# A change to a kernel

A Trainium2 kernel in raw Bass. Each change is traced through the code before it is run; then its result is given, and at the end why.

## The inputs

From the reference program:

~~~python
D_MODEL = 2048
BATCH = 1
SEQ = 256
DEPTH = 2
N_MIXERS = 2
N_HEADS = 16
HEAD_DIM = D_MODEL // N_HEADS
D_FF = 4 * D_MODEL
CONV_WIDTH = 3
Q_BLOCK = 128
N_ATTN_LAYERS = (DEPTH + 1) // 2
N_CONV_LAYERS = DEPTH // 2
N_MOD = 6
DEEPNORM_ALPHA = (2.0 * DEPTH) ** 0.25
DEEPNORM_BETA = (8.0 * DEPTH) ** -0.25
LN_EPS = 1e-5
MOD_INIT_SCALE = 0.1
kernel_name = "hybrid_stickbreak_shortconv_deepnorm_adaln"
_drawn_inputs = setup_inputs
def setup_inputs(seed: int = 0) -> dict:
    key = jax.random.key(seed)
    ks = jax.random.split(key, 20)
    d, f = D_MODEL, D_FF
    nrm = jax.random.normal
    x = nrm(ks[0], (BATCH, SEQ, d), jnp.float32)
    c = nrm(ks[1], (BATCH, d), jnp.float32)
    mod_w = nrm(ks[2], (DEPTH, d, N_MOD * d), jnp.float32) * (d ** -0.5) * MOD_INIT_SCALE
    mod_b = nrm(ks[3], (DEPTH, N_MOD * d), jnp.float32) * 0.01
    ln_g = 1.0 + 0.02 * nrm(ks[4], (DEPTH, 2, d), jnp.float32)
    ln_b = 0.02 * nrm(ks[5], (DEPTH, 2, d), jnp.float32)
    v_col_scale = jnp.concatenate([jnp.ones((2 * d,), jnp.float32),
                                   jnp.full((d,), DEEPNORM_BETA, jnp.float32)])
    attn_w_qkv = nrm(ks[6], (N_ATTN_LAYERS, d, 3 * d), jnp.float32) * (d ** -0.5) * v_col_scale
    attn_w_o = nrm(ks[7], (N_ATTN_LAYERS, d, d), jnp.float32) * (d ** -0.5) * DEEPNORM_BETA
    conv_w_in = nrm(ks[8], (N_CONV_LAYERS, d, 3 * d), jnp.float32) * (d ** -0.5)
    conv_w = nrm(ks[9], (N_CONV_LAYERS, CONV_WIDTH, d), jnp.float32) * (CONV_WIDTH ** -0.5)
    conv_b = nrm(ks[10], (N_CONV_LAYERS, d), jnp.float32) * 0.01
    conv_w_out = nrm(ks[11], (N_CONV_LAYERS, d, d), jnp.float32) * (d ** -0.5) * DEEPNORM_BETA
    mlp_w1 = nrm(ks[12], (DEPTH, d, f), jnp.float32) * (d ** -0.5) * DEEPNORM_BETA
    mlp_b1 = nrm(ks[13], (DEPTH, f), jnp.float32) * 0.01
    mlp_w2 = nrm(ks[14], (DEPTH, f, d), jnp.float32) * (f ** -0.5) * DEEPNORM_BETA
    mlp_b2 = nrm(ks[15], (DEPTH, d), jnp.float32) * 0.01
    return {"x": x, "c": c, "mod_w": mod_w, "mod_b": mod_b, "ln_g": ln_g, "ln_b": ln_b,
            "attn_w_qkv": attn_w_qkv, "attn_w_o": attn_w_o,
            "conv_w_in": conv_w_in, "conv_w": conv_w, "conv_b": conv_b, "conv_w_out": conv_w_out,
            "mlp_w1": mlp_w1, "mlp_b1": mlp_b1, "mlp_w2": mlp_w2, "mlp_b2": mlp_b2}
def setup_inputs(seed=0):
    import zlib
    import numpy as np
    out = dict(_drawn_inputs(seed))
    spreads = {}
    factors = {'mod_b': 5.646, 'conv_b': 8.0, 'mlp_b1': 8.0, 'mlp_b2': 5.372}
    for name, (base, spread) in spreads.items():
        noise = np.random.default_rng([zlib.crc32(name.encode()), seed]).standard_normal(out[name].shape)
        drawn = base * np.exp(spread * noise) if base else spread * noise
        out[name] = __import__('jax').numpy.asarray(drawn.astype(out[name].dtype))
    for name, factor in factors.items():
        out[name] = (out[name] * factor).astype(out[name].dtype)
    return out
~~~

## The kernel

This version passes the check below. Parts that the changes do not touch are left out, as marked.

~~~python
from contextlib import ExitStack
import numpy as np
import concourse.bass as bass
from concourse import mybir
F32 = mybir.dt.float32
F32R = mybir.dt.float32r
ALU = mybir.AluOpType
ACT = mybir.ActivationFunctionType
ds = bass.ds
P = 128
CREDIT_RAW = 8
CREDIT_SPLIT = 4
CREDIT_BANKS = 2
CREDIT_STAGE = 2
SHIFT_M, SCALE_M, GATE_M, SHIFT_F, SCALE_F, GATE_F = range(6)
def build_trunk(nc, x, c, mod_w, mod_b, ln_g, ln_b, attn_w_qkv, attn_w_o,
                conv_w_in, conv_w, conv_b, conv_w_out, mlp_w1, mlp_b1, mlp_w2, mlp_b2, out):
    _, T, D = x.shape
    DEPTH = mod_w.shape[0]
    FF = mlp_w1.shape[2]
    KT = D // P
    TT = T // P
    HEADS = KT
    GC = 512
    GT = GC // P
    NCH = 8
    CK = KT // NCH
    NG = D // GC
    FC = FF // D
    SLOTS = 4
    ALPHA = (2.0 * DEPTH) ** 0.25
# ... lines 32 to 34 left out
    W_QK = 0
    W_V = W_QK + 2 * NG
    W_O = W_V + NG
    W_MLP = [W_O + NG, 0]
# ... lines 39 to 43 left out
    S_MLP = [0, S_CONV + 2 * NG]
    OPEN = 2
# ... lines 46 to 52 left out
    M_ATTN = 0
    M_MLP = [4 * NG, 0]
    M_CONV = M_MLP[0] + 2 * NG * FC
    M_MLP[1] = M_CONV + 4 * NG
    MODT = 6 * KT
    STRIP_ATTN = 3 * KT // (4 * NG)
# ... lines 59 to 61 left out
    STRIP_MAX = max(STRIP_ATTN, STRIP_W1, STRIP_W2, STRIP_CONV) * P
    SUBS = 4
    SK = KT // SUBS
    V_C, V_MODB, V_LNG = 0, KT, KT + DEPTH * MODT
    V_LNB = V_LNG + 2 * DEPTH * KT
# ... lines 67 to 72 left out
    with ctx:
        def sb(name, shape, dt=F32):
            return ctx.enter_context(nc.sbuf_tensor(name, shape, dt))
        def sem(name):
            return ctx.enter_context(nc.semaphore(name))
        with ExitStack() as early:
            q_t = early.enter_context(nc.sbuf_tensor("q_t", [P, KT, T], F32))
            k_t = early.enter_context(nc.sbuf_tensor("k_t", [P, KT, T], F32))
            v_tok = early.enter_context(nc.sbuf_tensor("v_tok", [P, TT, D], F32))
# ... lines 82 to 86 left out
        h_high = sb("h_high", [P, KT, T], F32R)
        h_low = sb("h_low", [P, KT, T], F32R)
        raw = sb("raw", [P, NCH, CK, GC])
        w_high = sb("w_high", [P, SLOTS, CK, GC], F32R)
        w_low = sb("w_low", [P, SLOTS, CK, GC], F32R)
        mod_raw = sb("mod_raw", [P, SUBS, SK, STRIP_MAX])
        mod_acc = sb("mod_acc", [P, 2, 2, GC])
        stage = sb("stage", [P, 2, GT, T])
        gated = sb("gated", [P, GT, T + 2])
        ZC = T + P
        sig_rows = stage[:, :, :, :].rearrange("p a g t -> p (a g t)")
        soft = [sig_rows[:, i * ZC:(i + 1) * ZC] for i in range(2)]
        sp = [sig_rows[:, (2 + i) * ZC:(3 + i) * ZC] for i in range(3)]
        probs = sb("probs", [P, 3, ZC])
        vrow = sig_rows[:, 0:5 * P].rearrange("p (b n) -> p b n", b=5)
        ln_pair = probs[:, :, :].rearrange("p a z -> p (a z)")
# ... lines 103 to 111 left out
        ones = sb("ones", [P, 1])
        neg_ones = sb("neg_ones", [P, P])
        neg_tri = sb("neg_tri", [P, P])
        zeros = sb("zeros", [P, T])
        pivot_of = sb("pivot_of", [P, P])
        ln_tmp = sb("ln_tmp", [P, 6, T])
        var_t, root_t, new_t, piv_t, off_t, off2_t = (ln_tmp[:, i, :] for i in range(6))
        GATE1, SC1, A_, B_, RES_A, RES_B = range(6)
# ... lines 120 to 125 stand in the diff
        raw_in = [sem(f"raw_in{j}") for j in range(NCH)]
        mod_in = [sem(f"mod_in{r}") for r in range(SUBS)]
        raw_used = sem("raw_used")
        high_done = sem("high_done")
        chunk_mult = sem("chunk_mult")
# ... lines 131 to 145 left out
        att_z, att_act, att_l = sem("att_z"), sem("att_act"), sem("att_l")
        att_sp, att_spm, att_cum = sem("att_sp"), sem("att_spm"), sem("att_cum")
        att_a, att_am, att_o = sem("att_a"), sem("att_am"), sem("att_o")
        att_hi, att_lo = sem("att_hi"), sem("att_lo")
        conv_step = sem("conv_step")
        conv_c = sem("conv_c")
        mod_comb = sem("mod_comb")
# ... lines 153 to 180 left out
        def _(sp_):
            mod_units = mod_rows[0].rearrange("p k (u n) -> p k u n", n=D)
            for r in range(QUARTERS):
                for n in range(QC):
# ... lines 185 to 187 left out
                    if n < QM:
                        j, part = n // 2, 1 - n % 2
# ... lines 190 to 194 left out
            def load_sub(strip, r):
                m, layer, tiles, t0 = strip
                sp_.wait_ge(mod_chain, m * KT + (MC0 - KT + SK * (r + 1)))
                sp_.dma_start(mod_raw[:, r, :, 0:tiles * P],
                              mod_rows[layer][:, SK * r:SK * (r + 1), ds(t0 * P, tiles * P)]
                              ).then_inc(mod_in[r], 16)
            def load_group(w, rows, k0, col, strip=None):
                for j in range(NCH):
                    sp_.wait_ge(raw_used, w * NCH + (PRE * NCH + j + 1))
# ... lines 204 to 217 left out
            def load_mlp(layer):
                w0, m0 = W_MLP[layer], M_MLP[layer]
# ... lines 220 to 247 left out
        def _(pool):
            pool.memset(ident[:], 0.0).then_inc(consts, 1)
            pool.memset(neg_tri[:], -1.0).then_inc(consts, 1)
            pool.memset(neg_ones[:], -1.0).then_inc(consts, 1)
            pool.memset(mean_of[:], 1.0 / D).then_inc(consts, 1)
            pool.memset(ones[:], 1.0).then_inc(consts, 1)
            pool.memset(zeros[:], 0.0).then_inc(consts, 1)
            pool.memset(gated[:, :, 0:2], 0.0).then_inc(consts, 1)
            pool.memset(pivot_of[:], 1.0 / (D - GC)).then_inc(consts, 1)
# ... lines 257 to 265 left out
            for s in range(HEADS + 2):
                if s < HEADS:
                    pool.wait_ge(att_sp, s + 1)
                    causal(sp[s % 3], att_spm)
                if s >= 2:
                    pool.wait_ge(att_a, s - 1)
                    causal(probs[:, (s - 2) % 3, :], att_am)
            n_coef = [0]
            def step(ins):
                n_coef[0] += 1
                ins.then_inc(coefs, 1)
# ... lines 277 to 281 left out
            def sum_squares(n):
                for b in range(NG - 1):
                    pool.wait_ge(ln_sq, 7 * n + b + 1)
                    s = stage[:, b % 2]
                    for a in range(2):
                        if b == 0 and a == 0:
                            continue
                        first = b == 0
                        if not first:
                            pool.wait_ge(ln_q, 5 * n + 2 * b + a - 1)
                        pool.tensor_tensor(q_pair, s[:, 0:2] if first else q_pair, s[:, 2 * a:2 * a + 2],
                                           ALU.add).then_inc(ln_q, 1)
            def coefficients(n):
# ... lines 295 to 301 left out
                step(pool.tensor_scalar(k[:, SC1], mod[:, sc:sc + KT], 1.0, 1.0, ALU.add, ALU.mult))
                step(pool.tensor_tensor(k[:, A_], k[:, SC1], g, ALU.mult))
                step(pool.tensor_tensor(k[:, B_], k[:, SC1], b, ALU.mult))
                step(pool.tensor_tensor(k[:, B_], k[:, B_], mod[:, sh:sh + KT], ALU.add))
                step(pool.tensor_scalar(k[:, RES_A], g, ALPHA, 0.0, ALU.mult, ALU.add))
                step(pool.tensor_scalar(k[:, RES_B], b, ALPHA, 0.0, ALU.mult, ALU.add))
            def residual(n):
                for m in range(KT):
                    pool.wait_ge(ln_x, n * KT + m + 1)
                    pool.tensor_scalar(res[:, m, :], y[:, m, :], coef[:, n, RES_A, m:m + 1],
                                       coef[:, n, RES_B, m:m + 1], ALU.mult, ALU.add).then_inc(res_done, 1)
                    if n % 2 == 0:
# ... lines 314 to 316 left out
                        pool.tensor_scalar(y[:, m, :], zeros[:], vec[:, b2:b2 + 1], 1.0, ALU.add, ALU.mult
                                           ).then_inc(y_init, 1)
            gate_need = [KT // STRIP_ATTN + 1, M_CONV - NG, M_CONV, M_MLP[1] + NG * FC]
            need = [M_MLP[0], M_CONV, M_MLP[1]]
            for n in range(2 * DEPTH):
                pool.wait_ge(mod_done, MD0 + gate_need[n])
                gate_coefficient(n)
                sum_squares(n)
                if n < 2 * DEPTH - 1:
                    pool.wait_ge(mod_done, MD0 + need[n])
                    coefficients(n)
# ... lines 328 to 334 stand in the diff
        def _(act):
            batches = [
                [c.rearrange("b (k p) -> (b k) p", p=P), mod_b[0].rearrange("(k p) -> k p", p=P)],
                [mod_b[1].rearrange("(k p) -> k p", p=P)],
                [ln_g.rearrange("i j (k p) -> (i j k) p", p=P), ln_b.rearrange("i j (k p) -> (i j k) p", p=P)],
# ... lines 340 to 343 left out
            for b, parts in enumerate(batches):
                row = 0
                for part in parts:
                    n = part.shape[0]
                    act.dma_start(vrow[row:row + n, b, :], part).then_inc(small_in, 16)
# ... lines 349 to 353 left out
            act.activation(vec[:, 0:V_CW], bank[7][:, 0:V_CW], ACT.Copy).then_inc(turned_out, 1)
            act.activation(vec[:, V_CW:V_ALL], bank[6][:, 0:V_ALL - V_CW], ACT.Copy).then_inc(turned_out, 1)
            act.wait_ge(turned_out, 1)
            act.activation(cond[:, 0, :], vec[:, V_C:V_C + KT], ACT.Exp, scale=-1.0).then_inc(cond_act, 1)
            for b in range(TT * NG):
                t, g = b // NG, b % NG
                act.wait_ge(turned, 5 + b + 1)
                act.activation(res[:, GT * g:GT * (g + 1), t * P:(t + 1) * P],
                               bank[b % 4][:, :].rearrange("p (k t) -> p k t", k=GT), ACT.Copy,
                               scale=ALPHA).then_inc(turned_out, 1)
            def high(w, j):
                act.wait_ge(raw_in[j], (w + PRE) * 16 + 16)
                act.wait_ge(chunk_mult, w * NCH + (j + 1))
                act.activation(w_high[:, j % SLOTS], raw[:, j], ACT.Copy).then_inc(high_done, 1)
            def highs(w):
                for j in range(SLOTS, NCH):
                    high(w, j)
                for j in range(SLOTS):
                    high(w + 1, j)
                act.wait_ge(chunk_mult, w * NCH + (CREDIT_SPLIT + NCH))
            def make_h(n):
                act.wait_ge(coefs, COEF_DONE[n - 1])
                for m0, m1 in BLOCKS:
# ... lines 377 to 381 left out
                    for m in range(m0, m1):
                        ins = act.activation(stage_tiles(m, m + 1)[:, 0, :], y[:, m, :], ACT.Identity,
                                             scale=coef[:, n - 1, A_, m:m + 1], bias=coef[:, n - 1, B_, m:m + 1])
                        ins.then_inc(h_act, 1)
                    act.wait_ge(h_act, n * KT + m1)
                    act.activation(h_high[:, m0:m1, :], stage_tiles(m0, m1), ACT.Copy).then_inc(h_high_done, m1 - m0)
            act.wait_ge(turned_out, 2 + TT * NG)
            with act.Fori(0, QUARTERS // 2) as i:
                for q in range(2):
                    for n in range(QW):
                        at = q * QC + QM + n
                        act.wait_ge(raw_in[at % NCH], i * (16 * 2 * QC // NCH) + 16 * (at // NCH + 1))
                        act.wait_ge(chunk_mult, i * (2 * QW) + (q * QW + n + 1))
                        act.activation(w_high[:, n % SLOTS], raw[:, at % NCH], ACT.Copy).then_inc(high_done, 1)
                    act.wait_ge(cond_dve, i * 2 + (q + 4))
                    for m in range(GT):
                        t = i * (2 * GT) + (q * GT + m)
                        act.activation(stage[:, q, m, :], res[:, ds(t, 1), :].rearrange("p k t -> p (k t)"),
                                       ACT.Identity, scale=coef0[:, ds(t, 1)], bias=mod[:, ds(t, 1)]
                                       ).then_inc(h_act, 1)
                    act.wait_ge(h_act, i * (2 * GT) + (q + 1) * GT)
                    act.activation(h_high[:, ds(i * (2 * GT) + q * GT, GT), :], stage[:, q], ACT.Copy
                                   ).then_inc(h_high_done, GT)
            for j in range(SLOTS):
                high(OPEN, j)
            act.wait_ge(chunk_mult, OPEN * NCH + CREDIT_SPLIT)
            def empty(w, par, dst, scale=1.0, inc=banks_free):
                act.activation(dst(0), bank[2 * par][:, :], ACT.Copy, scale=scale)
                act.activation(dst(1), bank[2 * par + 1][:, :], ACT.Copy, scale=scale).then_inc(banks_free, 1)
            def to_tiles(t, g):
                return lambda b: t[:, ds(g * GT + 2 * b, 2), :].rearrange("p k t -> p (k t)")
            for g in range(OPEN):
                empty(None, g, to_tiles(q_t, g), ZSCALE)
            for g in range(OPEN, NG):
                highs(W_QK + g)
                empty(None, g % 2, to_tiles(q_t, g), ZSCALE)
            with act.Fori(0, NG // 2) as i:
# ... lines 419 to 445 stand in the diff
                        highs(w0 + g)
                        act.wait_ge(ln_t, n * KT + GT * (g + 1))
                        act.nop().then_inc(banks_free, 1)
                        continue
                    for j in range(SLOTS, NCH):
                        high(w0 + g, j)
# ... lines 452 to 459 left out
                    if n < 2 * DEPTH - 1:
                        for j in range(SLOTS):
                            high(w0 + g + 1, j)
# ... lines 463 to 471 left out
                act.activation(root_t, var_t, ACT.Ln).then_inc(ln_root, 1)
                act.wait_ge(ln_root, 2 * n + 1)
                act.activation(root_t, root_t, ACT.Exp, scale=-0.5).then_inc(ln_root, 1)
                if n < 2 * DEPTH - 1:
                    make_h(n + 1)
            def hidden_group(layer, f, g, par):
# ... lines 478 to 481 left out
                for m in range(GT):
                    ins = act.activation(stage[:, par, m, :], bank[2 * par + m // 2][:, T * (m % 2):T * (m % 2 + 1)],
                                         ACT.Relu, bias=vec[:, ds(f * KT + g * GT + (b1 + m), 1)])
                ins.then_inc(banks_free, 1)
# ... lines 486 to 488 left out
                act.activation(hid_high[:, ds(g * GT, GT), :], stage[:, par], ACT.Copy).then_inc(hidden_high, 1)
# ... lines 490 to 521 left out
            def rows_out(b):
                act.wait_ge(out_t, TT * b + 1)
                act.activation(tok[:, 0, b * GC:(b + 1) * GC], bank[(TT * b) % 4][:, :], ACT.Copy
                               ).then_inc(out_c, 1)
            for b in range(NG):
# ... lines 527 to 530 left out
                for m in range(GT * b, GT * (b + 1)):
                    act.wait_ge(ln_x, n * KT + m + 1)
                    act.activation(stage[:, b % 2, m % GT, :], y[:, m, :], ACT.Identity,
                                   scale=vec[:, V_LNG + n * KT + m:V_LNG + n * KT + m + 1],
                                   bias=vec[:, V_LNB + n * KT + m:V_LNB + n * KT + m + 1]
# ... lines 536 to 540 left out
        def _(dve):
            dve.nop().then_inc(raw_used, CREDIT_RAW)
            dve.nop().then_inc(post_done, CREDIT_STAGE)
            dve.wait_ge(cond_act, 1)
            dve.tensor_scalar(cond[:, 0, :], cond[:, 0, :], 1.0, None, ALU.add).then_inc(cond_dve, 1)
            dve.wait_ge(cond_dve, 1)
            dve.reciprocal(cond[:, 0, :], cond[:, 0, :]).then_inc(cond_dve, 1)
            dve.wait_ge(cond_dve, 2)
# ... lines 549 to 556 stand in the diff
                    dve.wait_ge(mod_chain, m * KT + (MC0 + k - 1))
                    dve.scalar_tensor_tensor(out=acc, in0=rows, scalar=cond[:, 1, k:k + 1], in1=acc,
                                             op0=ALU.mult, op1=ALU.add).then_inc(mod_chain, 1)
            def add_sub(m, r, tiles):
# ... lines 561 to 570 stand in the diff
                                  ALU.add).then_inc(mod_done, 1)
            with dve.Fori(0, QUARTERS // 2) as i:
                for q in range(2):
                    r = i * 2 + q
                    for n in range(QM):
                        at = q * QC + n
                        j, part = n // 2, n % 2
                        dve.wait_ge(raw_in[at % NCH], i * (16 * 2 * QC // NCH) + 16 * (at // NCH + 1))
                        for k in range(CK):
                            acc = mod_acc[:, k, part, :]
                            rows = raw[:, at % NCH, k, :]
                            c1 = cond[:, 1, CK * j + k:CK * j + k + 1]
                            if j == 0:
                                ins = dve.tensor_scalar(acc, rows, c1, None, ALU.mult)
                            else:
# ... lines 586 to 589 left out
                                ins = dve.scalar_tensor_tensor(out=acc, in0=rows, scalar=c1, in1=acc,
                                                               op0=ALU.mult, op1=ALU.add)
                            ins.then_inc(mod_chain if k == 0 else raw_used, 1)
                    dve.wait_ge(mod_chain, i * (2 * QM) + (q + 1) * QM)
                    dve.wait_ge(raw_used, i * (2 * QC) + (CREDIT_RAW + q * QC + QM))
                    dve.tensor_tensor(mod_acc[:, 0], mod_acc[:, 0], mod_acc[:, 1], ALU.add).then_inc(mod_comb, 1)
                    for n in range(QW):
                        at = q * QC + QM + n
                        dve.wait_ge(high_done, i * (2 * QW) + (q * QW + n + 1))
                        dve.tensor_tensor(w_low[:, n % SLOTS], raw[:, at % NCH], w_high[:, n % SLOTS].bitcast(F32),
                                          ALU.subtract).then_inc(raw_used, 1)
                    dve.wait_ge(mod_sums, r + 1)
                    for part, unit in ((0, SCALE_M), (1, SHIFT_M)):
                        dve.tensor_tensor(mod[:, ds(r * GT + unit * KT, GT)], mod_ps[:, GT * part:GT * (part + 1)],
                                          vec[:, ds(r * GT + (V_MODB + unit * KT), GT)], ALU.add
                                          ).then_inc(mod_done, 1)
                    dve.wait_ge(mod_done, i * 4 + 2 * (q + 1))
                    dve.tensor_scalar(coef0[:, ds(r * GT, GT)], mod[:, ds(r * GT + SCALE_M * KT, GT)], 1.0,
                                      1.0 / ALPHA, ALU.add, ALU.mult).then_inc(cond_dve, 1)
                    dve.wait_ge(h_high_done, i * (2 * GT) + (q + 1) * GT)
                    hs = ds(i * (2 * GT) + q * GT, GT)
                    dve.tensor_tensor(h_low[:, hs, :], stage[:, q], h_high[:, hs, :].bitcast(F32), ALU.subtract
                                      ).then_inc(h_done, GT)
            def low(w, j):
                dve.wait_ge(high_done, w * NCH + (j + 1))
                dve.tensor_tensor(w_low[:, j % SLOTS], raw[:, j], w_high[:, j % SLOTS].bitcast(F32),
                                  ALU.subtract).then_inc(raw_used, 1)
            def lows(w, strip=None, between=None, last=False):
                for j in range(SLOTS, NCH):
                    low(w, j)
                    if strip:
                        add_sub(strip[0], j - SLOTS, strip[1])
                if between:
                    between()
                for j in range(0 if last else SLOTS):
                    low(w + 1, j)
                    if strip and j == 0:
                        combine(*strip)
            def low_h(n, m0, m1):
                dve.wait_ge(h_high_done, n * KT + m1)
                dve.tensor_tensor(h_low[:, m0:m1, :], stage_tiles(m0, m1), h_high[:, m0:m1, :].bitcast(F32),
# ... lines 631 to 661 stand in the diff
                dve.scalar_tensor_tensor(out=var_t, in0=var_ps[:, 0:T], scalar=EPS, in1=off2_t, op0=ALU.add,
                                         op1=ALU.subtract).then_inc(ln_rs, 1)
                dve.wait_ge(ln_root, 2 * n + 2)
                dve.tensor_tensor(new_t, root_t, root_t, ALU.mult).then_inc(ln_rs, 1)
                dve.wait_ge(ln_rs, 4 * n + 2)
# ... lines 667 to 669 left out
                dve.scalar_tensor_tensor(out=root_t, in0=new_t, scalar=1.5, in1=root_t, op0=ALU.add,
                                         op1=ALU.mult).then_inc(ln_rs, 1)
                dve.wait_ge(ln_rs, 4 * n + 4)
                def normalise(m0, m1):
                    k = m1 - m0
                    yt = y[:, m0:m1, :]
                    off, root = (t.unsqueeze(1).to_broadcast([P, k, T]) for t in (off_t, root_t))
                    dve.tensor_tensor(yt, yt, off, ALU.subtract).then_inc(ln_y, 1)
                    dve.wait_ge(ln_y, len(BLOCKS) * n + BLOCKS.index((m0, m1)) + 1)
                    dve.tensor_tensor(yt, yt, root, ALU.mult).then_inc(ln_x, k)
                more = n < 2 * DEPTH - 1
# ... lines 681 to 688 stand in the diff
                dve.wait_ge(coefs, GATE_DONE[n])
                if n:
                    dve.wait_ge(res_done, n * KT)
                if mlp:
                    dve.wait_ge(post_done, CREDIT_STAGE + S_MLP[n // 2] + 2 * NG * FC - NG)
                piv = piv_t.unsqueeze(1).to_broadcast([P, GT, T])
                for g in range(NG):
                    last = g == NG - 1
                    if mlp:
                        for m in range(GT * g, GT * (g + 1)):
                            dve.scalar_tensor_tensor(out=y[:, m, :], in0=y[:, m, :],
                                                     scalar=coef[:, n, GATE1, m:m + 1], in1=res[:, m, :],
                                                     op0=ALU.mult, op1=ALU.add).then_inc(ln_base, 1)
                    def pivot():
                        dve.wait_ge(ln_piv, 2 * n + 2)
                        for b in range(NG):
                            ts = slice(GT * b, GT * (b + 1))
                            src = y if b < NG - 1 else base
# ... lines 707 to 713 stand in the diff
                        dve.wait_ge(ln_u, NG * (n + 1))
                    elif mlp:
                        dve.wait_ge(ln_base, (n // 2) * KT + GT * (g + 1))
                    for m in range(GT * g, GT * (g + 1)):
                        b = bank[2 * (g % 2) + (m % GT) // 2]
                        dve.scalar_tensor_tensor(out=y[:, m, :], in0=b[:, T * (m % 2):T * (m % 2 + 1)],
                                                 scalar=coef[:, n, GATE1, m:m + 1],
                                                 in1=(y if last else base)[:, m, :], op0=ALU.mult, op1=ALU.add
                                                 ).then_inc(ln_t, 1)
                    if not last:
                        dve.wait_ge(ln_t, n * KT + GT * (g + 1))
                        for a in range(2):
# ... lines 726 to 729 left out
                            dve.tensor_tensor(t_pair, y[:, 0:2, :] if g == 0 else t_pair,
                                              y[:, GT * g + 2 * a:GT * g + 2 * a + 2, :], ALU.add
                                              ).then_inc(ln_s, 1)
                    if strips:
                        write_mod(strips[0] + g, strips[2] + g * strips[1], strips[1])
                layer_norm(n)
            tail(0, W_O, (M_ATTN + 3 * NG, STRIP_ATTN, GATE_M * KT + 3 * NG * STRIP_ATTN))
            def hidden_group(layer, f, g, par):
                m = f * (2 * NG if layer == 0 else NG) + g + M_MLP[layer]
                lows(f * (2 * NG) + g + W_MLP[layer], (m, STRIP_W1))
                dve.wait_ge(hidden_high, f * NG + g + (layer * NG * FC + 1))
                dve.tensor_tensor(hid_low[:, ds(g * GT, GT), :], stage[:, par],
                                  hid_high[:, ds(g * GT, GT), :].bitcast(F32), ALU.subtract).then_inc(post_done, 1)
                write_mod(m, f * NG + g + (layer * MODT + GATE_F * KT), STRIP_W1)
            def down_group(layer, f, g, par):
# ... lines 745 to 750 left out
                dve.tensor_tensor(yt, yt, stage[:, par], ALU.add).then_inc(post_done, 1)
# ... lines 752 to 771 left out
            with dve.Fori(0, NG // 2) as i:
                for par in range(2):
# ... lines 774 to 781 left out
                    for tap in (2, 1, 0):
                        for m in range(GT):
# ... lines 784 to 787 left out
                            if tap == 2:
                                dve.tensor_scalar(yt, src, cw, vec[:, ds(g * GT + (V_CB + m), 1)], ALU.mult,
                                                  ALU.add).then_inc(conv_step, 1)
                            else:
                                ins = dve.scalar_tensor_tensor(out=yt, in0=src, scalar=cw, in1=yt, op0=ALU.mult,
                                                               op1=ALU.add)
                                if tap == 1:
                                    ins.then_inc(conv_step, 1)
                    ins.then_inc(post_done, 1)
                    write_mod(g + (M_CONV + NG),
                              g * STRIP_CONV + (MODT + SHIFT_F * KT + NG * STRIP_CONV), STRIP_CONV)
            with dve.Fori(0, NG // 2) as i:
                for par in range(2):
# ... lines 801 to 806 left out
                    dve.tensor_tensor(st, st, y[:, ds(g * GT, GT), :], ALU.mult).then_inc(conv_c, 1)
# ... lines 808 to 816 left out
            for b in range(NG):
                dve.wait_ge(out_t, TT * (b + 1))
                dve.tensor_copy(tok[:, 1, b * GC:(b + 1) * GC], bank[(TT * b + 1) % 4][:, :]).then_inc(out_v, 1)
        @block.tensor
        def _(pe):
            pe.nop().then_inc(chunk_mult, CREDIT_SPLIT)
            pe.wait_ge(consts, 9)
            pe.wait_ge(small_in, 16 * 9)
            rows = [KT + MODT, MODT, 4 * DEPTH * KT, 4 * KT + DEPTH * KT, DEPTH * FF // P]
            at = [0, KT + MODT, V_LNG, 0, V_B1 - V_CW]
            for b, n in enumerate(rows):
                dst = bank[7 if b < 3 else 6]
                pe.transpose(dst[:, at[b]:at[b] + n], vrow[0:n, b, :], ident[0:n, 0:n]).then_inc(turned, 1)
            pe.wait_ge(x_in, 16)
            for b in range(TT * NG):
# ... lines 832 to 834 left out
                for m in range(GT):
                    ins = pe.transpose(bank[b % 4][:, m * P:(m + 1) * P],
                                       tok[:, t, (GT * g + m) * P:(GT * g + m + 1) * P], ident[:])
                ins.then_inc(turned, 1)
            def tile_row(par, k, wh, wl, high, low, tokens=False):
                for m in range(TT if tokens else GT):
                    s = slice(m * P, (m + 1) * P)
                    if tokens:
                        dst = bank[2 * par + m][:, :]
                        pairs = [(high[:, k, s], wh), (high[:, k, s], wl), (low[:, k, s], wh)]
                        first = k == 0
                    else:
                        dst = bank[2 * par + m // 2][:, T * (m % 2):T * (m % 2 + 1)]
                        pairs = [(wh[:, s], high[:, k, :]), (wh[:, s], low[:, k, :]), (wl[:, s], high[:, k, :])]
                        first = k == 0 and m % 2 == 0
                    for n, (a, b) in enumerate(pairs):
# ... lines 851 to 860 stand in the diff
            pe.wait_ge(turned_out, 2 + TT * NG)
            for r in range(QUARTERS):
                pe.wait_ge(mod_comb, r + 1)
                for t in range(2 * GT):
                    ins = pe.matmul(mod_ps[:, t:t + 1], mod_acc[:, 0, t // GT, (t % GT) * P:(t % GT + 1) * P],
                                    ones[:], start=True, stop=True)
                ins.then_inc(mod_sums, 1)
                for n in range(QW):
# ... lines 869 to 871 left out
                    for kk in range(CK):
                        k = GT * r + CK * jj + kk
                        wh, wl = w_high[:, n % SLOTS, kk, :], w_low[:, n % SLOTS, kk, :]
                        ins = tile_row(g, k, wh, wl, h_high, h_low)
                    ins.then_inc(chunk_mult, 1)
            def group(w, par, high, low, ready, tokens=False, between=None):
                pe.wait_ge(banks_free, w + 1)
                for j in range(NCH):
                    ready(j)
                    pe.wait_ge(raw_used, w * NCH + (PRE * NCH + CREDIT_RAW + j + 1))
                    for kk in range(CK):
                        ins = tile_row(par, CK * j + kk, w_high[:, j % SLOTS, kk, :], w_low[:, j % SLOTS, kk, :],
                                       high, low, tokens)
                    ins.then_inc(chunk_mult, 1)
                    if between and j == SLOTS - 1:
                        between()
            def h_ready(n):
                return lambda j: pe.wait_ge(h_done, n * KT + CK * (j + 1))
            with pe.Fori(0, NG - OPEN // 2) as i:
# ... lines 891 to 940 stand in the diff
                for a in range(2):
                    pe.matmul(var_ps[:, 0:T], mean_of[:], q_pair[:, a, :], start=(a == 0), stop=False)
                for m in range(KT - GT, KT):
                    pe.wait_ge(ln_t, n * KT + m + 1)
                    ins = pe.matmul(off_ps[:, 0:T], mean_of[:], y[:, m, :], start=(m == KT - GT), stop=(m == KT - 1))
                ins.then_inc(ln_off, 1)
                for m in range(GT):
                    pe.wait_ge(ln_sq, 7 * n + NG - 1 + m + 1)
                    ins = pe.matmul(var_ps[:, 0:T], mean_of[:], stage[:, 1, m, :], start=False, stop=(m == GT - 1))
                ins.then_inc(ln_var, 1)
            def mlp(layer):
                w0, s0 = W_MLP[layer], S_MLP[layer]
                steps = 2 * NG if layer == 0 else NG
                def up(f):
                    with pe.Fori(0, NG // 2) as i:
                        for par in range(2):
                            group(f * (2 * NG) + i * 2 + (w0 + par), par, h_high, h_low, h_ready(2 * layer + 1))
                            sum_mod(f * steps + i * 2 + (M_MLP[layer] + par), STRIP_W1)
                def hidden_ready(f):
                    return lambda j: pe.wait_ge(post_done, f * (2 * NG) + (CREDIT_STAGE + s0 + CK * j // GT + 1))
                with pe.Fori(0, FC - 1) as f:
                    up(f)
                    with pe.Fori(0, NG // 2) as i:
                        for par in range(2):
                            group(f * (2 * NG) + i * 2 + (w0 + NG + par), par, hid_high, hid_low, hidden_ready(f))
                            if layer == 0:
                                sum_mod(f * steps + i * 2 + (M_MLP[0] + NG + par), STRIP_W2)
                up(FC - 1)
                tail(2 * layer + 1, w0 + 2 * NG * FC - NG, hid_high, hid_low, hidden_ready(FC - 1),
# ... lines 970 to 980 left out
            for b in range(NG):
                pe.wait_ge(h_act, 2 * DEPTH * KT + GT * (b + 1))
                for t in range(TT):
                    if b >= 2:
                        pe.wait_ge((out_c, out_v)[t], b - 1)
                    for m in range(GT):
                        ins = pe.transpose(bank[(TT * b + t) % 4][:, m * P:(m + 1) * P],
                                           stage[:, b % 2, m, t * P:(t + 1) * P], ident[:])
                    ins.then_inc(out_t, 1)
# ... lines 990 to 1005 left out
~~~

## The check

Each version is built for the chip and then run in the instruction-level simulator with its race detector on. The run must end, and the outputs must be finite and agree with the reference within bounds. A version can fail by a data race, a semaphore race, a deadlock, NaN or inf, wrong values, a read of memory that it has not written, or a refusal by the build. The simulator fills memory that was never written with NaN and refuses most reads of bytes that still belong to an earlier tile. The race detector takes semaphore waits and drains, with what follows from them, as order. Queue order serves between TensorE's matmuls and transposes, except in the row-tile case below; on another engine it does not order a compute instruction's write after an earlier compute instruction's read, whatever the distance. It also counts as data races, when nothing orders them, two engines on one PSUM bank and 32-partition quadrant, reads included; two matmuls from different row tiles of one tiling mode into one bank and quadrant; and two Pool instructions in which different Q7 cores both read or both write the same 16 partitions, the cores being counted from each operand's start partition. A wait on an engine's compute instruction covers its earlier compute instructions. Most reads of SBUF or PSUM bytes last written under another tensor's name are refused, padding included.

## Change 1, to the kernel above

~~~diff
--- before.py
+++ after.py
@@ -120,6 +120,11 @@
         bank = [ctx.enter_context(nc.psum_tensor(f"bank{i}", [P, 512], F32)) for i in range(8)]
         mod_ps = bank[4]
         piv_ps, off_ps, var_ps = bank[5], bank[6], bank[7]
+        z_ps = [bank[5], bank[6], bank[7]]
+        o_ps = [bank[2][:, 0:T], bank[3][:, 0:T]]
+        LEAD = 3
+        STEPS = HEADS + 3
+        M_HEADS = 3 * NG - OPEN
         small_in = sem("small_in")
         x_in = sem("x_in")
         consts = sem("consts")
@@ -328,7 +333,7 @@
                     residual(n)
         GATE_DONE = [7 * n + 1 for n in range(2 * DEPTH)]
         COEF_DONE = [7 * n + 7 for n in range(2 * DEPTH - 1)]
-        BLOCKS = [(0, 1), (1, 2), (2, 4)] + [(GT * b, GT * (b + 1)) for b in range(1, NG)]
+        BLOCKS = [(0, 1), (1, 2), (2, 4), (4, 6), (6, 8)] + [(GT * b, GT * (b + 1)) for b in range(2, NG)]
         def stage_tiles(m0, m1):
             return stage[:, (m0 // GT) % 2, m0 % GT:m0 % GT + m1 - m0, :]
         @block.scalar
@@ -419,27 +424,36 @@
                 for par in range(2):
                     highs(i * 2 + (W_QK + NG + par))
                     empty(None, par, to_tiles(k_t, i * 2 + par))
-            with act.Fori(0, NG // 2) as i:
-                for par in range(2):
-                    highs(i * 2 + (W_V + par))
-                    empty(None, par, lambda b: v_tok[:, b, ds((i * 2 + par) * GC, GC)])
-            for s in range(HEADS + 2):
-                if s < HEADS:
-                    e = soft[s % 2]
-                    act.wait_ge(att_z, s + 1)
-                    if s >= 2:
-                        act.wait_ge(att_sp, s - 1)
-                    act.activation(e, bank[s % 4][:, 0:ZC], ACT.Abs).then_inc(att_act, 1)
-                    act.wait_ge(att_act, 2 * s + 1)
-                    act.activation(e, e, ACT.Exp, scale=-1.0).then_inc(att_act, 1)
-                    act.wait_ge(att_act, 2 * s + 2)
-                    act.activation(e, e, ACT.Ln, bias=1.0).then_inc(att_l, 1)
+            def soft_log(s):
+                e = soft[s % 2]
+                act.wait_ge(att_z, s + 1)
                 if s >= 2:
-                    a = s - 2
-                    act.wait_ge(att_cum, a + 1)
-                    if a >= 3:
-                        act.wait_ge(att_o, a - 2)
-                    act.activation(probs[:, a % 3, :], bank[a % 4][:, 0:ZC], ACT.Exp).then_inc(att_a, 1)
+                    act.wait_ge(att_sp, s - 1)
+                act.activation(e, z_ps[s % 3][:, 0:ZC], ACT.Abs).then_inc(att_act, 1)
+                act.wait_ge(att_act, 2 * s + 1)
+                act.activation(e, e, ACT.Exp, scale=-1.0).then_inc(att_act, 1)
+                act.wait_ge(att_act, 2 * s + 2)
+                act.activation(e, e, ACT.Ln, bias=1.0).then_inc(att_l, 1)
+            for g in range(NG):
+                if g < NG - 1:
+                    highs(W_V + g)
+                else:
+                    for j in range(SLOTS, NCH):
+                        high(W_V + g, j)
+                    for s in range(LEAD):
+                        soft_log(s)
+                    for j in range(SLOTS):
+                        high(W_O, j)
+                    act.wait_ge(chunk_mult, W_O * NCH + CREDIT_SPLIT)
+                empty(None, g % 2, lambda b: v_tok[:, b, g * GC:(g + 1) * GC])
+            for s in range(2, HEADS + 2):
+                if LEAD <= s < HEADS:
+                    soft_log(s)
+                a = s - 2
+                act.wait_ge(att_cum, a + 1)
+                if a >= 3:
+                    act.wait_ge(att_o, a - 2)
+                act.activation(probs[:, a % 3, :], z_ps[a % 3][:, 0:ZC], ACT.Exp).then_inc(att_a, 1)
             def tail(n, w0):
                 for g in range(NG):
                     if g < NG - 1:
@@ -549,8 +563,8 @@
             dve.wait_ge(turned_out, 2)
             dve.tensor_tensor(cond[:, 1, :], cond[:, 0, :], vec[:, V_C:V_C + KT], ALU.mult).then_inc(cond_dve, 1)
             dve.wait_ge(cond_dve, 3)
-            def add_rows(m, k, rows, cols):
-                acc = mod_acc[:, k % 2, 0, 0:cols]
+            def add_rows(m, k, rows, cols, part=0):
+                acc = mod_acc[:, k % 2, part, 0:cols]
                 if k < 2:
                     dve.tensor_scalar(acc, rows, cond[:, 1, k:k + 1], None, ALU.mult).then_inc(mod_chain, 1)
                 else:
@@ -561,10 +575,10 @@
                 dve.wait_ge(mod_in[r], m * 16 + 16)
                 for k in range(SK):
                     add_rows(m, SK * r + k, mod_raw[:, r, k, 0:tiles * P], tiles * P)
-            def combine(m, tiles):
+            def combine(m, tiles, part=0):
                 dve.wait_ge(mod_chain, m * KT + (MC0 + KT))
-                dve.tensor_tensor(mod_acc[:, 0, 0, 0:tiles * P], mod_acc[:, 0, 0, 0:tiles * P],
-                                  mod_acc[:, 1, 0, 0:tiles * P], ALU.add).then_inc(mod_comb, 1)
+                dve.tensor_tensor(mod_acc[:, 0, part, 0:tiles * P], mod_acc[:, 0, part, 0:tiles * P],
+                                  mod_acc[:, 1, part, 0:tiles * P], ALU.add).then_inc(mod_comb, 1)
             def write_mod(m, tile, tiles):
                 dve.wait_ge(mod_sums, m + (QUARTERS + 1))
                 dve.tensor_tensor(mod[:, ds(tile, tiles)], mod_ps[:, 0:tiles], vec[:, ds(tile + V_MODB, tiles)],
@@ -631,31 +645,34 @@
                                   ALU.subtract).then_inc(h_done, m1 - m0)
             for j in range(SLOTS):
                 low(OPEN, j)
-            with dve.Fori(0, 3 * NG - OPEN) as g:
+            with dve.Fori(0, 3 * NG - OPEN - 1) as g:
                 lows(g + (W_QK + OPEN), (g + M_ATTN, STRIP_ATTN))
                 write_mod(g + M_ATTN, g * STRIP_ATTN + GATE_M * KT, STRIP_ATTN)
-            for s in range(HEADS + 3):
+            def softplus(s):
+                dve.wait_ge(att_l, s + 1)
+                if s >= 3:
+                    dve.wait_ge(att_cum, s - 2)
+                dve.scalar_tensor_tensor(out=sp[s % 3], in0=z_ps[s % 3][:, 0:ZC], scalar=0.0,
+                                         in1=soft[s % 2], op0=ALU.max, op1=ALU.add).then_inc(att_sp, 1)
+            lows(W_O - 1, (M_HEADS - 1, STRIP_ATTN), lambda: [softplus(s) for s in range(LEAD)])
+            write_mod(M_HEADS - 1, (M_HEADS - 1) * STRIP_ATTN + GATE_M * KT, STRIP_ATTN)
+            for s in range(LEAD, STEPS):
                 if s < HEADS:
-                    dve.wait_ge(att_l, s + 1)
-                    if s >= 3:
-                        dve.wait_ge(att_cum, s - 2)
-                    dve.scalar_tensor_tensor(out=sp[s % 3], in0=bank[s % 4][:, 0:ZC], scalar=0.0,
-                                             in1=soft[s % 2], op0=ALU.max, op1=ALU.add).then_inc(att_sp, 1)
-                if s >= 3:
-                    o = s - 3
-                    dve.wait_ge(att_o, o + 1)
-                    dve.tensor_copy(h_high[:, o, :], bank[6 + o % 2][:, 0:T]).then_inc(att_hi, 1)
-                    dve.wait_ge(att_hi, o + 1)
-                    dve.tensor_tensor(h_low[:, o, :], bank[6 + o % 2][:, 0:T], h_high[:, o, :].bitcast(F32),
-                                      ALU.subtract).then_inc(att_lo, 1)
-                if s in (2 * SUBS, 4 * SUBS):
-                    m = 3 * NG - OPEN + s // (2 * SUBS) - 1
-                    write_mod(m, m * STRIP_ATTN + GATE_M * KT, STRIP_ATTN)
-                if s % 2 == 0 and s < HEADS:
-                    m = 3 * NG - OPEN + s // (2 * SUBS)
-                    add_sub(m, (s // 2) % SUBS, STRIP_ATTN)
-                    if (s // 2) % SUBS == SUBS - 1:
-                        combine(m, STRIP_ATTN)
+                    softplus(s)
+                o = s - 3
+                dve.wait_ge(att_o, o + 1)
+                dve.tensor_copy(h_high[:, o, :], o_ps[o % 2]).then_inc(att_hi, 1)
+                m, k0 = divmod(2 * (s - LEAD), KT)
+                dve.wait_ge(mod_in[k0 // SK], (M_HEADS + m) * 16 + 16)
+                for k in (k0, k0 + 1):
+                    add_rows(M_HEADS + m, k, mod_raw[:, k // SK, k % SK, 0:STRIP_ATTN * P], STRIP_ATTN * P, m)
+                dve.wait_ge(att_hi, o + 1)
+                dve.tensor_tensor(h_low[:, o, :], o_ps[o % 2], h_high[:, o, :].bitcast(F32),
+                                  ALU.subtract).then_inc(att_lo, 1)
+                if k0 + 2 == KT:
+                    combine(M_HEADS + m, STRIP_ATTN, m)
+                if s == STEPS // 2 + 5:
+                    write_mod(M_HEADS, M_HEADS * STRIP_ATTN + GATE_M * KT, STRIP_ATTN)
             def layer_norm(n):
                 dve.wait_ge(ln_off, 3 * n + 3)
                 dve.wait_ge(ln_var, n + 1)
@@ -681,8 +698,9 @@
                 for b in range(len(BLOCKS) + 1):
                     if b < len(BLOCKS):
                         normalise(*BLOCKS[b])
-                    if more and b >= 1:
-                        low_h(n + 1, *BLOCKS[b - 1])
+                    if more and b:
+                        for behind in {1: (0, 1), 2: ()}.get(b, (b - 1,)):
+                            low_h(n + 1, *BLOCKS[behind])
             def tail(n, w0, strips):
                 mlp = n % 2 == 1
                 base = y if mlp else res
@@ -707,7 +725,10 @@
                             if b == NG - 1 and mlp:
                                 dve.wait_ge(ln_base, (n // 2 + 1) * KT)
                             dve.tensor_tensor(y[:, ts, :], src[:, ts, :], piv, ALU.subtract).then_inc(ln_u, 1)
-                    lows(w0 + g, strips and (strips[0] + g, strips[1]), pivot if last else None,
+                    def strip_of_heads():
+                        write_mod(M_HEADS + 1, (M_HEADS + 1) * STRIP_ATTN + GATE_M * KT, STRIP_ATTN)
+                    lows(w0 + g, strips and (strips[0] + g, strips[1]),
+                         pivot if last else strip_of_heads if n == 0 and g == 0 else None,
                          last and n == 2 * DEPTH - 1)
                     dve.wait_ge(chunk_mult, (w0 + g) * NCH + (CREDIT_SPLIT + NCH))
                     if last:
@@ -851,10 +872,10 @@
                         ins = pe.matmul(dst, a, b, start=first and n == 0,
                                         stop=(k == KT - 1 and n == 2), skip_group_check=True)
                 return ins
-            def sum_mod(m, tiles):
+            def sum_mod(m, tiles, part=0):
                 pe.wait_ge(mod_comb, m + (QUARTERS + 1))
                 for t in range(tiles):
-                    ins = pe.matmul(mod_ps[:, t:t + 1], mod_acc[:, 0, 0, t * P:(t + 1) * P], ones[:],
+                    ins = pe.matmul(mod_ps[:, t:t + 1], mod_acc[:, 0, part, t * P:(t + 1) * P], ones[:],
                                     start=True, stop=True)
                 ins.then_inc(mod_sums, 1)
             pe.wait_ge(consts, 10)
@@ -891,50 +912,66 @@
                 for par in range(2):
                     group(i * 2 + (W_QK + OPEN + par), par, h_high, h_low, h_ready(0))
                     sum_mod(i * 2 + (M_ATTN + par), STRIP_ATTN)
-            with pe.Fori(0, NG // 2) as i:
-                for par in range(2):
-                    group(i * 2 + (W_V + par), par, h_high, h_low, h_ready(0), tokens=True)
-                    sum_mod(i * 2 + (M_ATTN + 2 * NG - OPEN + par), STRIP_ATTN)
+            def scores(s):
+                z = z_ps[s % 3]
+                if s >= 3:
+                    pe.wait_ge(att_a, s - 2)
+                pe.matmul(z[:, 0:T], k_t[:, s, 0:P], q_t[:, s, :], start=True, stop=False,
+                          skip_group_check=True)
+                pe.matmul(z[:, T:ZC], k_t[:, s, P:T], q_t[:, s, P:T], start=False, stop=True,
+                          skip_group_check=True).then_inc(att_z, 1)
+            def sums(a):
+                z, m = z_ps[a % 3], sp[a % 3]
+                pe.wait_ge(att_spm, a + 1)
+                pe.matmul(z[:, 0:T], neg_tri[:], m[:, 0:T], start=False, stop=False, skip_group_check=True)
+                pe.matmul(z[:, P:T], neg_ones[:], m[:, T:ZC], start=False, stop=False, skip_group_check=True)
+                pe.matmul(z[:, T:ZC], neg_tri[:], m[:, T:ZC], start=False, stop=True,
+                          skip_group_check=True).then_inc(att_cum, 1)
+            def output(o):
+                dst = o_ps[o % 2]
+                pe.wait_ge(att_am, o + 1)
+                if o >= 2:
+                    pe.wait_ge(att_lo, o - 1)
+                pe.matmul(dst, v_tok[:, 0, o * P:(o + 1) * P], probs[:, o % 3, 0:T],
+                          start=True, stop=False, skip_group_check=True)
+                pe.matmul(dst[:, P:T], v_tok[:, 1, o * P:(o + 1) * P], probs[:, o % 3, T:ZC],
+                          start=False, stop=True, skip_group_check=True).then_inc(att_o, 1)
+            def heads(s):
+                if 2 <= s < HEADS + 2:
+                    sums(s - 2)
+                if LEAD <= s < HEADS:
+                    scores(s)
+                if s >= 3:
+                    output(s - 3)
+            for g in range(NG):
+                if g == NG - 1:
+                    for s in range(LEAD):
+                        scores(s)
+                group(W_V + g, g % 2, h_high, h_low, h_ready(0), tokens=True)
+                sum_mod(M_ATTN + 2 * NG - OPEN + g, STRIP_ATTN)
             pe.wait_ge(banks_free, CREDIT_BANKS + W_O)
-            for s in range(HEADS + 3):
-                if s < HEADS:
-                    z = bank[s % 4]
-                    if s >= 4:
-                        pe.wait_ge(att_a, s - 3)
-                    pe.matmul(z[:, 0:T], k_t[:, s, 0:P], q_t[:, s, :], start=True, stop=False,
-                              skip_group_check=True)
-                    pe.matmul(z[:, T:ZC], k_t[:, s, P:T], q_t[:, s, P:T], start=False, stop=True,
-                              skip_group_check=True).then_inc(att_z, 1)
-                if 2 <= s < HEADS + 2:
-                    a = s - 2
-                    z, m = bank[a % 4], sp[a % 3]
-                    pe.wait_ge(att_spm, a + 1)
-                    pe.matmul(z[:, 0:T], neg_tri[:], m[:, 0:T], start=False, stop=False, skip_group_check=True)
-                    pe.matmul(z[:, P:T], neg_ones[:], m[:, T:ZC], start=False, stop=False, skip_group_check=True)
-                    pe.matmul(z[:, T:ZC], neg_tri[:], m[:, T:ZC], start=False, stop=True,
-                              skip_group_check=True).then_inc(att_cum, 1)
-                if s >= 3:
-                    o = s - 3
-                    dst = bank[6 + o % 2]
-                    pe.wait_ge(att_am, o + 1)
-                    if o >= 2:
-                        pe.wait_ge(att_lo, o - 1)
-                    pe.matmul(dst[:, 0:T], v_tok[:, 0, o * P:(o + 1) * P], probs[:, o % 3, 0:T],
-                              start=True, stop=False, skip_group_check=True)
-                    pe.matmul(dst[:, P:T], v_tok[:, 1, o * P:(o + 1) * P], probs[:, o % 3, T:ZC],
-                              start=False, stop=True, skip_group_check=True).then_inc(att_o, 1)
-                if s in (2 * SUBS - 1, 4 * SUBS - 1):
-                    sum_mod(M_ATTN + 3 * NG - OPEN + s // (2 * SUBS), STRIP_ATTN)
+            for s in range(2, STEPS - 2):
+                heads(s)
+                if s == STEPS // 2 + 3:
+                    sum_mod(M_HEADS, STRIP_ATTN)
             def o_ready(j):
                 pe.wait_ge(att_lo, CK * (j + 1))
+            def o_ready_first(j):
+                if j in (1, 2):
+                    heads(STEPS - 3 + j)
+                o_ready(j)
             def tail(n, w0, high, low, ready, strips):
                 def pivot():
                     pe.wait_ge(ln_s, 5 * (n + 1))
                     for a in range(2):
                         ins = pe.matmul(piv_ps[:, 0:T], pivot_of[:], t_pair[:, a, :], start=(a == 0), stop=(a == 1))
                     ins.then_inc(ln_piv, 1)
+                def strip_of_heads():
+                    sum_mod(M_HEADS + 1, STRIP_ATTN, 1)
                 for g in range(NG):
-                    group(w0 + g, g % 2, high, low, ready, between=pivot if g == NG - 1 else None)
+                    first = n == 0 and g == 0
+                    group(w0 + g, g % 2, high, low, o_ready_first if first else ready,
+                          between=pivot if g == NG - 1 else strip_of_heads if first else None)
                     if strips:
                         sum_mod(strips[0] + g, strips[1])
                 pe.wait_ge(ln_q, 5 * (n + 1))
~~~

### Trace

Step 1. Hunks in order, with D=2048: KT=16, NG=4, NCH=8, CK=2, SLOTS=4, HEADS=16, STRIP_ATTN=48//16=3, W_V=8, W_O=12, STEPS=19, M_HEADS=10.
- Declarations: scores move to banks 5, 6, 7 (`z_ps`), head outputs to banks 2, 3 (`o_ps`).
- `BLOCKS` becomes seven entries; (4,8) splits.
- ACT: V loop unrolled; `soft_log(0..2)` goes inside the last V group.
- DVE `add_rows`/`combine`: a `part` index into `mod_acc`.
- DVE head loop: softplus 0..2 inside `lows(11)`; strips 10 and 11 spread over s=3..18.
- `low_h` order; `strip_of_heads` in tail g=0.
- PE: `sum_mod` part; `scores`/`sums`/`output`; the last two steps run inside group 12.

Step 2. Are q_t and k_t ready when `scores(0..2)` runs before group 11? Group 10 has already waited `banks_free >= 11`; with CREDIT_BANKS=2 that is nine empties, groups 0..8. The last k_t group is 7. PE queue order carries that to `scores`. Banks 6 and 7 last held the vector transposes, read by ACT before `turned_out` 2, and PE waited `2 + TT * NG`. Bank 5 has no printed earlier reader. `start=True` on z[:,0:256], then z[:,256:384] with its bits clear, writes all 384 columns.

Step 3. Can the last V group deadlock? ACT does high(11,4..7), then soft_log 0, 1, 2, then high(12,0..3). soft_log(2) needs `att_sp` 1. DVE in `lows(11)` does low(11,4..7) with strip 9, whose highs precede soft_log, then softplus(0), needing `att_l` 1. softplus(2) needs `att_l` 3. PE group 11 chunks 4..7 need only low(11,·), issued before `between`. high(12,0) waits chunk_mult 97, less credit 4 = 93, i.e. group 11's chunk 4. The final wait, 12*8+4=100, is the value that `highs(11)` used. No cycle.

Step 4. Is stage, which holds `soft` and `sp`, still in use then? Its last users were the h build, read by DVE into h_low with `h_done`. PE waited `h_done` in the groups, ACT and DVE are behind chunk_mult, and V groups empty into v_tok. Free.

Step 5. Steady state, s=8. PE: sums(6) waits `att_spm` 7 and adds into z_ps[0]; scores(8) takes z_ps[2], last used by head 5, and waits `att_a` 6, the Exp of head 5. softplus(5) is ordered before that Exp through att_sp, att_spm and att_cum. output(5) waits `att_am` 6 and `att_lo` 4, so head 3 has left bank 3. ACT s=8: soft_log(8) needs att_z 9 and att_sp 7, then exp(6) needs att_cum 7. DVE s=8: softplus(8) needs att_cum 6, freeing sp[2]. Pool step 7 gives att_am 6 and needs att_sp 8, which DVE's iteration 7 supplies. Everything needed comes from an earlier step or an earlier point of the same step.

Step 6. First trips: PE s=2 sums(0); s=3 sums(1), scores(3) on att_a 1, output(0). ACT s=2 skips soft_log, does exp(0), then s=3 soft_log(3). DVE s=3: softplus(3), then att_o 1. It closes.

Step 7. Bank 2/3 conflict? Group 11 (par 1) used 2 and 3; `pe.wait_ge(banks_free, CREDIT_BANKS + W_O)` = 14 means it was emptied before output(0). Group 12 uses banks 0 and 1. Group 13 writes 2 and 3, but group 12's j=7 already waited `att_lo` 16, so DVE's last read is done.

Step 8. Last trips. The loop runs s=2..16; `heads(STEPS - 3 + j)` gives 17 at j=1 (sums(15), output(14)) and 18 at j=2 (output(15)). j=0 needs att_lo 2, j=1 needs 4, j=7 needs 16. Chunks 0..3 of W_O were split in `lows(11)`, so PE does not need DVE beyond its head loop before j=4. DVE s=18 needs att_o 16, given at j=2. ACT's exp(15) needs att_cum 16, given at j=1; its tail follows. high(12,7) needs chunk j=3 multiplied, with att_lo 8. No cycle.

Step 9. h_high tile 0 is overwritten while group 11 reads it? The copy waits `att_o` 1, from a matmul after group 11 in PE order, and matmuls complete in program order by the Trainium skill's TensorE page.

Step 10. Strips. k0 = 2(s-3): strip 10 on s=3..10, strip 11 on s=11..18; each `mod_in` wait matches its sub. combine(10) at s=10; PE sum_mod(10) after heads(12); DVE write_mod(10) at s=14, needing att_o only to 11 before it. combine(11) at s=18; PE `strip_of_heads` at j=3 waits it; DVE write_mod(11) sits after low(12,4..7) and before combine(12). Increments of mod_comb, mod_sums and mod_done stay in strip order.

Step 11. Does a strip overwrite `mod_acc` still being read? Strip 10 starts after write_mod(9), hence after sum_mod(9). Strip 11 writes part 1, unused since the quarters, whose sums DVE waited for. Strip 12 on part 0 follows write_mod(10). The tail's sum_mod(12) reads part 0 by default. In bank 4, sum_mod(11) follows combine(11), which follows write_mod(10)'s read; sum_mod(12) follows write_mod(11) likewise. Width 384 fits GC=512.

Step 12. SP's order for strips 10 and 11 against W_O is partly unseen. What the new code consumes keeps the old order: strip 9 before W_O 0..3, then 10, 11, then W_O 4..7 with 12.

Step 13. `BLOCKS`: (0,1),(1,2),(2,4),(4,6),(6,8),(8,12),(12,16). `stage_tiles(6,8)` is half 1, tiles 2..3, within a half. `low_h`: b=1 handles blocks 0 and 1, b=2 none, b=3..7 blocks 2..6; each once and in order, each after its own normalise. ln_y uses len(BLOCKS) both for count and stride. h_done still grows by tiles. The stage-reuse wait in make_h (lines 377 to 381) is left out; halves are reused only from block (8,12), as with the old list.

Step 14. Aliases in the tail: t_pair lies in probs; DVE writes it after att_o 16, the last read of probs. ACT's stage squares follow att_cum 16, after the last sp read. piv, off and var use banks 5..7 only after att_am 16, beyond all z reads.

Step 15. Operands: no Pool access to PSUM; each DVE instruction has at most one PSUM input (in the head loop `o_ps`, `z_ps` or `mod_ps`). SBUF does not grow.

Step 16. No fault was found. The riskiest access is the head outputs sharing banks 2 and 3 with the projections, closed by the `banks_free` 14 wait and by `o_ready` at j=7. The remaining doubt is the unseen make_h wait. The forecast is a pass.

Verdict before the run: it passes the check (chance of passing: 83 in 100).

### Result

The version passed the check.

## Why change 1 passed

A near version failed with a data race:

~~~text
PsumBankConflict: PSUM bank conflict (core 0): PE WRITE(bank2) and the earlier DVE READ(bank2) both use PSUM bank 2, partitions 0-31, and nothing orders them: the earlier instruction is DVE instruction #439 and engine PE is only synchronized with DVE instructions through #435.
Prior Instruction I-5482 : DVE TensorTensor wait:S[att_hi]>=1 out=[dt.float32r@h_low_set:[[4096, 128], [1, 256]]] in=[dt.float32@bank2_set:[[512, 128], [1, 256]], dt.float32@h_high_set:[[4096, 128], [1, 256]]] op=AluOpType.subtract  update:S[att_lo]++1
[cut]
~~~

From that version to this one (the hunks that bear on the fault; 6 others are left out):

~~~diff
--- before.py
+++ after.py
@@ -121,6 +121,6 @@
         mod_ps = bank[4]
         piv_ps, off_ps, var_ps = bank[5], bank[6], bank[7]
-        z_ps = [bank[5], bank[6], bank[7], bank[3]]
-        o_ps = [bank[2][:, 0:T], bank[2][:, T:2 * T]]
+        z_ps = [bank[5], bank[6], bank[7]]
+        o_ps = [bank[2][:, 0:T], bank[3][:, 0:T]]
         LEAD = 3
         STEPS = HEADS + 3
~~~

The easiest place to break is `output(o)`. It waits `att_lo` only for `o >= 2`, and then only to `o - 1`, so heads 0 to o-2 are finished while DVE may still be reading head o-1. That is safe only if consecutive heads use different banks.

`o_ps = [bank[2][:, 0:T], bank[3][:, 0:T]]` provides this. Output(1) writes bank 3 while DVE reads head 0 in bank 2, and output(2) returns to bank 2 after `att_lo` 1.

The near version put both halves in bank 2: `bank[2][:, 0:T], bank[2][:, T:2 * T]`. Its message names a DVE read of bank 2 that waits `att_hi` 1 and feeds `att_lo`, which is the `h_low` subtraction of head 0. The PE write is likely output(1), which has no `att_lo` wait. Different columns do not help: the check and the PSUM skill page both count a collision by bank and quadrant.

Freeing bank 3 cost the scores their fourth bank. With three, `pe.wait_ge(att_a, s - 2)` holds scores(s) until the Exp of head s-3 has read the same bank.

The trace in hindsight. The forecast was right. Step 5 decided it: "`att_lo` 4, so head 3 has left bank 3" gives the alternation and its wait. Step 7 closes the sharing with the projections.

Step 10 has one false count: "needing att_o only to 11 before it". At s=14, o=11, and `dve.wait_ge(att_o, o + 1)` is 12. No cycle follows, since PE issues `sum_mod(M_HEADS)` after `heads(12)` and output(11) in `heads(14)`, neither waiting for that `write_mod`.

Step 12 (SP order) and step 13 (the wait in `make_h`) rested on left-out lines, as they said. Step 14 took "t_pair lies in probs" from a definition not printed. The pass settles these doubts for the simulator's check only; a chip was not run.

To carry over. When PSUM outputs are double-buffered with a wait that frees only the buffer before last, check that the two buffers lie in different banks; two column halves of one bank still collide between PE and DVE.
